# A change to a kernel

A Trainium2 kernel in raw Bass. Each change is traced through the code before it is run; then its result is given, and at the end why.

## The inputs

From the reference program:

~~~python
D_MODEL = 1024
BATCH = 1
SEQ = 256
DEPTH = 2
GRID_W = 64
CTX_LEN = 256
N_MIXERS = 3
N_MOD = 9
D_FF = 2816
MACARON_W = 0.5
NORM_EPS = 1e-6
NEG_INF = -1e9
DA_HEADS = 8
DA_HEAD_DIM = 64
DA_Q_BLOCK = 128
ROPE_BASE = 10000.0
ROPE_PAIRS = DA_HEAD_DIM // 4
NA_HEADS = 16
NA_HEAD_DIM = D_MODEL // NA_HEADS
NA_ROWS = 8
NA_COLS = 16
RW_HEAD = 64
RW_HEADS = D_MODEL // RW_HEAD
RW_DECAY_LORA = 64
RW_AAA_LORA = 64
RW_GATE_LORA = 160
RW_LN_EPS = 64e-5
RMS_EPS = 1e-6
Q_BLOCK = 128
MLA_HEADS = 4
MLA_NOPE = 64
MLA_ROPE = 32
MLA_V = 64
MLA_Q_LORA = 256
MLA_KV_LORA = 128
MLA_WIDTH = MLA_HEADS * MLA_V
ROPE_THETA = 10000.0
GDN_HEADS = 4
GDN_DK = 128
GDN_DV = 128
GDN_CONV = 4
GDN_CHUNK = 64
GDN_WIDTH = GDN_HEADS * GDN_DV
MOBA_HEADS = 4
MOBA_DH = 64
MOBA_BLOCK = 256
MOBA_TOPK = 3
MOBA_WIDTH = MOBA_HEADS * MOBA_DH
T5_BUCKETS = 32
T5_MAX_DIST = 2048
MIX_WIDTH = MLA_WIDTH + GDN_WIDTH + MOBA_WIDTH
IN_COLS = sum(IN_SIZES)
_drawn_inputs = setup_inputs
def setup_inputs(seed=0):
    out = dict(first_inputs(seed))
    for name, value in second_inputs(seed + 1).items():
        if name != "x":
            out[name + "_2"] = value
    return out
def setup_inputs(seed=0):
    import zlib
    import numpy as np
    out = dict(_drawn_inputs(seed))
    spreads = {}
    factors = {'da_subln_g': 3.15,
     'na_rpb': 5.884,
     'norm_w_2': 6.126,
     'mla_q_norm_2': 8.0,
     'mla_kv_norm_2': 8.0,
     'gdn_norm_w_2': 8.0,
     't5_table_2': 3.663,
     'final_norm_w_2': 2.808}
    for name, (base, spread) in spreads.items():
        noise = np.random.default_rng([zlib.crc32(name.encode()), seed]).standard_normal(out[name].shape)
        drawn = base * np.exp(spread * noise) if base else spread * noise
        out[name] = __import__('jax').numpy.asarray(drawn.astype(out[name].dtype))
    for name, factor in factors.items():
        out[name] = (out[name] * factor).astype(out[name].dtype)
    return out
~~~

## The kernel

This version passes the check below. Parts that the changes do not touch are left out, as marked.

~~~python
from contextlib import ExitStack, contextmanager
import numpy as np
import concourse.bass as bass
from concourse import mybir
F32 = mybir.dt.float32
F32R = mybir.dt.float32r
ALU = mybir.AluOpType
ACT = mybir.ActivationFunctionType
AX = mybir.AxisListType
P = 128
D = 1024
DC = D // P
CTX, SEQ = 256, 256
T = CTX + SEQ
TT = T // P
LAYERS = 2
# ... lines 17 to 69 left out
    tok = np.arange(SEQ)
# ... lines 71 to 108 left out
STAT_W = 112
# ... lines 110 to 113 left out
    def up(self, k=1):
        self.n += k
        return self.now()
# ... lines 117 to 122 left out
    def take(self):
        bank = self.first + self.n % self.count
        free = self.n // self.count
        if self.turn is not None:
            free = self.turn + free
        return bank, self.up(), free
# ... lines 129 to 131 left out
        before = [t.n for t, _ in tallies]
# ... lines 133 to 144 left out
def build(nc, A, out, const, tab_dram, rows_dram):
    with ExitStack() as ctx:
        def sb(name, shape):
            return ctx.enter_context(nc.sbuf_tensor(name, shape, F32))
        def sem(name):
            return ctx.enter_context(nc.semaphore(name))
        banks = ctx.enter_context(nc.psum_tensor("banks", [P, 8, 512], F32))
        psum = [banks[:, b, :] for b in range(8)]
        hT = sb("hT", [P, DC, T])
# ... lines 154 to 159 left out
        yT = sb("yT", [P, DC, T])
# ... lines 161 to 164 left out
        vec = sb("vec", [P, 4, P])
# ... lines 166 to 171 left out
        stat = sb("stat", [P, 2, 32])
# ... lines 173 to 209 left out
        bigc = big[:, :].rearrange("p (c t) -> p c t", t=T)
# ... lines 211 to 217 left out
        stage = yT[:, :, :].rearrange("p a b -> p (a b)").rearrange("p (m n) -> p m n", n=D)
# ... lines 219 to 267 left out
        V_C, V_CC, V_NW = 96, 104, 112
        V_FIN, V_SUB, V_Q, V_KV, V_GN = 72, 80, 81, 85, 87
# ... lines 270 to 300 left out
        out_done = sem("out_done")
        gemm_full = sem("gemm_full")
        gemm_free = [sem(f"gemm_free{b}") for b in range(4)]
        small_full = sem("small_full")
# ... lines 305 to 307 left out
        vec_step = sem("vec_step")
        act_step = sem("act_step")
        t5_set = sem("t5_set")
        h_ready = sem("h_ready")
# ... lines 312 to 315 left out
        sq_ready = sem("sq_ready")
        var_ready = sem("var_ready")
# ... lines 318 to 339 left out
        hb_free = [sem(f"hb_free{b}") for b in range(8)]
        hw_full = sem("hw_full")
# ... lines 342 to 378 left out
        hprob_ready = sem("hprob_ready")
        hprobT_ready = sem("hprobT_ready")
        y_taken = sem("y_taken")
        y_scaled = sem("y_scaled")
        v_hyb = sem("v_hyb")
# ... lines 384 to 390 stand in the diff
        p_ready = sem("p_ready")
        v_ready = sem("v_ready")
        on_ready = sem("on_ready")
        block = ctx.enter_context(nc.Block())
        def da_items():
            for h in range(8):
                for t in range(TT):
                    nk = CTX if t < CTX // P else T
                    yield dict(
                        q=[bigc[64 * j:64 * j + 64, h, t * P:t * P + P] for j in range(2)],
                        k=[bigc[64 * j:64 * j + 64, 8 + h, 0:nk] for j in range(2)], nk=nk, scale=0.125,
                        v=[vtok[:, kt, h * P:h * P + P] for kt in range(nk // P)], rows=(0, P), cols=t * P)
        def na_items():
            for p in range(NA_H // 2):
                for t in range(SEQ // P):
                    yield dict(
                        q=[bigc[64 * j:64 * j + 64, p, CTX + t * P:CTX + t * P + P] for j in range(2)],
                        k=[bigc[64 * j:64 * j + 64, 8 + p, :] for j in range(2)], pair=p, tile=t,
# ... lines 409 to 426 left out
        HY_BLOCKS = [5, 7, 6, 14, 4, 3, 0, 11, 1, 9, 8, 2, 15, 13, 12, 10]
# ... lines 428 to 462 left out
        def hy_products():
            plan, uses, full = {}, [0] * 8, dict.fromkeys("wg", 0)
            def take(key, kind, taken, counted=1):
                full[kind] += counted
                plan[key] = (taken, [uses[b] for b in taken], full[kind])
                for b in taken:
                    uses[b] += 1
            for l in range(LAYERS):
                for tok, taken in HY_PE_BANKS:
                    if tok[0] == "W":
                        b = HY_BLOCKS.index(tok[1])
                        if b == 0:
                            take((l, "W", tok[1]), "w", [0, 1])
                            take((l, "W", HY_BLOCKS[1]), "w", [2])
                        elif tok[2] == 0:
                            take((l, "W", tok[1]), "w", [(b + 1) % 2])
                    elif tok[0] == "O":
                        if tok[1] == 0 and tok[2] == 0:
# ... lines 481 to 487 stand in the diff
        HP, HB_USES = hy_products()
        FIN_BANKS = ((0, 1), (7, 2))
        HY_DIAGS = [tok for tok in HY_DVE if tok[0] in ("Di", "Md", "Fd")]
        HY_STATS = [tok for tok in HY_DVE if tok[0] in ("St", "Ms", "Fs")]
        def hy_diag(tok):
            a = {"Di": lambda g, p: (8 * g + 4 * p, 4), "Md": lambda p: (16 + 2 * p, 2), "Fd": lambda p: (24 + 4 * p, 4)}[tok[0]](*tok[1:])
            return (*a, diags[HY_DIAGS.index(tok) % 2])
        HALF_W = STAT_W // 2
# ... lines 496 to 520 left out
            def take(key, bank=None, counted=1):
                nonlocal full, turn
                full += counted
                if bank is None:
                    bank = turn % 2
                    turn += 1
                plan[key] = (bank, uses[bank], full)
                uses[bank] += 1
# ... lines 529 to 545 left out
        GA, GA_USES = da_products()
# ... lines 547 to 563 left out
        NG, NG_USES = na_products()
# ... lines 565 to 587 left out
        def _(sp):
            sp.dma_start(cst[:, 0:FIRST_TABLES], const[:, 0:FIRST_TABLES]).then_inc(const_in, 16)
            def ada_piece(m):
                n, s = HEAD_PIECE[m], HEAD_SLOT[m]
                sp.dma_start(adaw[s], ada_cols[0][:, :, n * ADA_N:(n + 1) * ADA_N]).then_inc(ada_in[s], 16)
            sp.dma_start(stage[:, 0:2, :], A["ctx"][0].rearrange("(m p) n -> p m n", p=P)).then_inc(x_in, 16)
            sp.dma_start(stage[:, 2:4, :], A["x"][0].rearrange("(m p) n -> p m n", p=P)).then_inc(x_in, 16)
            ada_piece(0)
            nblk = Tally()
            def block_in(s, pairs):
                b = nblk.now()
                if not isinstance(b, int) or b >= 2:
                    sp.wait_ge(w_lo, b - 1)
                nblk.up()
                for dst, src in pairs:
                    sp.dma_start(dst, src).then_inc(w_in[s], 16)
            def stream(n, parts):
# ... lines 605 to 609 left out
                if nblk.n == 0:
# ... lines 611 to 614 left out
                    sp.wait_ge(ada_full, 1)
                    ada_piece(4)
                    sp.dma_start(cst[:, FIRST_TABLES:], const[:, FIRST_TABLES:]).then_inc(tables_in, 16)
# ... lines 618 to 637 left out
            for st in run:
# ... lines 639 to 648 left out
                elif st == "da":
                    sp.wait_ge(line_ready, 1)
                    sp.dma_start(tab_dram, tline).then_inc(line_out, 16)
# ... lines 652 to 655 left out
                elif st == "na":
                    w = A["na_w_in"][0].rearrange("(k p) n -> p k n", p=P)
                    base = A["na_rpb"][0, 0, 0, 0:1]
                    def tables(hh, ts=range(2)):
                        for t in ts:
                            into = rawb_in[hh] if hh or t else rawb_first
                            for rr in range(2):
# ... lines 663 to 665 left out
                                sp.dma_start(rawb[t][hh][64 * rr:64 * rr + 64], src).then_inc(into, 16)
                    for b in range(12):
                        block_in(b % 2, columns(w, DC, 256, (D, 0, 2 * D)[b % 3])(b % 2, b // 3))
                        if b == 2:
                            sp.wait_ge(u_ready, U_BEFORE_NA - 2 * DC + 4)
                            tables(0, [0])
                        elif b == 3:
                            sp.wait_ge(u_ready, U_BEFORE_NA)
# ... lines 674 to 676 left out
                        elif b == 9:
                            sp.wait_ge(bias_ready, 2 * HH // 2 - 1)
                            sp.wait_ge(line_out, 16)
                            src = bass.AP(tensor=tab_dram.tensor, offset=tab_dram.offset, ap=[[1, P], [TAB, 5], [1, SEQ]])
                            sp.dma_start(brev[:, :, :], src).then_inc(brev_in, 16)
                    stream(4, columns(A[st + "_w_out"][0].rearrange("(k p) n -> p k n", p=P), DC, 256))
                elif st.startswith("hy"):
                    l = int(st[2])
                    w = A["w_in_2"][l].rearrange("(k p) n -> p k n", p=P)
                    for n, blk in enumerate(HY_BLOCKS):
# ... lines 687 to 692 left out
                        if n == 1:
                            if l == 0:
                                sp.wait_ge(on_ready, 16)
                            else:
                                sp.wait_ge(u_ready, U_BEFORE_HY1)
                            sp.dma_start(wuq, A["mla_w_uq_2"][l].rearrange("(a p) n -> p a n", p=P)).then_inc(mla_in, 16)
                            sp.dma_start(wukv, A["mla_w_ukv_2"][l]).then_inc(mla_in, 16)
                    w = A["w_out_2"][l].rearrange("(k p) n -> p k n", p=P)
# ... lines 701 to 710 stand in the diff
            a = rootR[:, j, t:t + 1]
            return bass.AP(tensor=a.tensor, offset=a.offset, ap=[a.ap[0], [0, P]])
        def wide(ap, m):
            return bass.AP(tensor=ap.tensor, offset=ap.offset, ap=[ap.ap[0], ap.ap[1], [0, m]])
        def shape_of(st):
            return (CTX, [1]) if st in ("ffn11", "na") else (0, [0, 1])
        def triple(st, k):
            return ring3[:, 0 if k == 0 else 1 + k % 2] if st.startswith("ffn") else bigc[:, 3 * k:3 * k + 3, :]
        SUB = {"ffn00": (0, 0), "da": (0, 1), "ffn01": (0, 2), "ffn10": (1, 0), "na": (1, 1), "ffn11": (1, 2)}
        ident, flip, ones, upto = c("ident"), c("flip"), c("ones"), c("upto")
        STEPS = MLA_QK ** -0.5
        @block.tensor
        def _(pe):
            gemm, small, opsum = Banks(0, 4), Banks(4, 2), Banks(6, 2)
            tl = {k: Tally() for k in ("u", "g", "w", "sq", "sum", "diag", "qkv", "v", "probn", "probT", "bias", "on",
                                       "vh", "aa", "ada", "adat", "p", "sq2", "half")}
            mm = nc.tensor.matmul
# ... lines 728 to 765 left out
            def sbank():
                return bank(small, small_free)
            def stats(groups, nt):
                o = sbank()
                for g, parts in enumerate(groups):
                    for t in range(nt):
                        for k, a in enumerate(parts):
                            ins = mm(o[:, g * nt + t:g * nt + t + STAT_W], a[:, t * P:t * P + P], ones[:, 0:STAT_W],
                                     start=(k == 0), stop=(k == len(parts) - 1))
                ins.then_inc(small_full, 1)
# ... lines 776 to 782 left out
            def own_stats():
                o = sbank()
                for k in (4, 5, 6, 7, None):
                    if k is None:
                        pe.wait_ge(sum_ready, tl["sum"].up())
                    else:
                        pe.wait_ge(sq_ready, k + 1)
# ... lines 790 to 794 left out
                ins.then_inc(small_full, 1)
# ... lines 796 to 816 left out
                        unit(0, 2)
                        ada_turn()
                        for e in range(1, 4):
                            unit(e, 2)
                return ins
            def first_sums():
# ... lines 823 to 830 stand in the diff
                spread(SEQ)
            def postnorm(st, c0):
                total, last8 = triple(st, 0), triple(st, DC - 1)
                l, sub = SUB[st]
                assert gemm.n % gemm.count == 0
                def column_sums(b, src, by, first=True, last=True):
                    for t in range((T - c0) // P):
                        a = c0 + t * P
                        ins = mm(psum[b][:, t * P:t * P + STAT_W], src[:, a:a + P], by(a // CTX),
                                 start=first and t == 0, stop=last and t == (T - c0) // P - 1)
                    return ins
                def all_ones(s):
                    return ones[:, 0:STAT_W]
                def one_and_gate2(s):
                    return wide(gate2[:, s, :], HALF_W)
                def gate(s):
                    return wide(coefG[:, 3 * l + sub, DC - 1, s:s + 1], STAT_W)
# ... lines 848 to 852 left out
                pe.wait_ge(sq_ready, tl["sq"].up(DC))
# ... lines 854 to 869 left out
            def product3(o, parts):
                for n, (a, b, wait) in enumerate(parts):
                    if wait is not None:
                        pe.wait_ge(*wait)
                    ins = product_step(o, a, b, n == 0, n == len(parts) - 1)
                return ins
# ... lines 876 to 914 left out
            def da_heads():
# ... lines 916 to 919 left out
                def ga(*key):
                    slot, before, _ = GA[key]
# ... lines 922 to 931 left out
                for n in DA_STEPS:
# ... lines 933 to 965 left out
                    if h is not None:
                        pe.wait_ge(sq_ready, tl["sq"].up())
# ... lines 968 to 1016 left out
            def na_heads():
# ... lines 1018 to 1021 left out
                def unit_bank(m):
                    slot, before, _ = NG["unit", m]
# ... lines 1024 to 1034 left out
                for m in NA_STEPS:
                    g, i = da_unit(m)
                    n, j = divmod(m, 2)
                    if m == NA_TURN:
                        slot, before, _ = NG["turn", m]
# ... lines 1040 to 1103 left out
            def hybrid(l):
# ... lines 1105 to 1112 left out
                def take(*key):
                    taken, uses, _ = HP[(l, *key)]
                    for b, n in zip(taken, uses):
                        if n:
                            pe.wait_ge(hb_free[b], n)
                    return psum[taken[0]]
# ... lines 1119 to 1128 left out
                for tok in HY_PE:
                    kind, *at_ = tok
                    if kind == "W":
# ... lines 1132 to 1134 left out
                        if b == 0:
# ... lines 1136 to 1146 left out
                            ins.then_inc(hw_full, 1)
# ... lines 1148 to 1169 left out
                        if j or width <= P:
                            ins.then_inc(hw_full, 1)
# ... lines 1172 to 1187 left out
                    elif kind in ("Di", "Fd"):
                        _, _, d = hy_diag(tok)
                        pe.wait_ge(hd_ready, l * len(HY_DIAGS) + HY_DIAGS.index(tok) + 1)
                        o = take(*tok)
                        mm(o, ones, d, start=True, stop=True).then_inc(hg_full, 1)
# ... lines 1193 to 1199 left out
                    elif kind == "Cu":
                        pe.wait_ge(gate_set, l + 1)
                        o = take(*tok)
                        mm(o[:, 0:GN], upto, gs[:, 9, :], start=True, stop=True).then_inc(hg_full, 1)
# ... lines 1204 to 1231 left out
                    elif kind == "P":
# ... lines 1233 to 1239 left out
                        taken = HP[(l, *tok)][0]
# ... lines 1241 to 1286 left out
                    elif kind == "Md":
                        _, _, d = hy_diag(tok)
                        pe.wait_ge(hd_ready, l * len(HY_DIAGS) + HY_DIAGS.index(tok) + 1)
                        o = take(*tok)
                        mm(o[:, 0:SEQ], ones, d[:, 0:SEQ], start=True, stop=True).then_inc(hg_full, 1)
# ... lines 1292 to 1312 left out
                    elif kind == "Mv":
# ... lines 1314 to 1317 left out
                        mm(o, ckv[:, t * P:t * P + P], wukv[:, :], start=True, stop=True).then_inc(hg_full, 1)
# ... lines 1319 to 1359 left out
                    elif kind == "Av":
# ... lines 1361 to 1368 left out
                        for kt in range(t + 1):
                            for j in range(2):
                                ins = mm(o[64 * j:64 * j + 64, 0:P], it["v"][j][kt], hprobT[:, i % 2, j, kt, :],
                                         start=(kt == 0), stop=(kt == t))
                        ins.then_inc(hg_full, 1)
                    elif kind == "O":
                        b, j = at_
                        cols = slice(j * P, j * P + P)
                        if b == 0:
                            if j == 0:
                                w["out"] = weights(0, DC, 256)
                                w["two"] = [take("O", 0, c_) for c_ in range(2)]
                            pe.wait_ge(u_ready, u0 + DC + count(0, HY_DVE, "V", 2 * j))
                            for k in (2 * j, 2 * j + 1):
                                for c_ in range(2):
                                    ins = product_step(w["two"][c_][:, 0:SEQ], both(w["out"], k, slice(c_ * P, c_ * P + P)),
                                                       both(u2, k, slice(CTX, T)), k == 0, k == DC - 1)
                            if j == 3:
                                ins.then_inc(hw_full, 1)
                            continue
                        if j == 0:
                            w["out"] = weights(b % 2, DC, 256)
# ... lines 1391 to 1397 stand in the diff
            pe.wait_ge(x_in, 32)
            for k in range(DC):
                if k == 4:
                    pe.wait_ge(vec_in, 16 * 12)
                    o = sbank()
                    for j, r in enumerate((128, 89, 72, 96)):
                        ins = nc.tensor.transpose(o[:, j * P:j * P + r], vraw[0:r, j, :], ident[0:r, 0:r])
                    ins.then_inc(small_full, 1)
                b, _, _ = gemm.take()
                if k >= 4:
                    pe.wait_ge(h_ready, k - 3)
                o = psum[b]
                for t in range(TT):
                    ins = nc.tensor.transpose(o[:, t * P:t * P + P], stage[:, t, k * P:k * P + P], ident)
# ... lines 1412 to 1419 left out
            for st in run:
                c0, streams = shape_of(st)
                if st.startswith("ffn"):
# ... lines 1423 to 1450 left out
                    for part, kc in enumerate((F0, FC - F0)):
# ... lines 1452 to 1459 left out
                        if st == run[0] and part == 1:
# ... lines 1461 to 1464 left out
                            mm(o[0:5, 0:TAB], t5w[:, :], c("hot")[0:33, :], start=True, stop=True).then_inc(small_full, 1)
# ... lines 1466 to 1483 left out
            def final_turn(b):
                pe.wait_ge(fin_in, b + 1)
                for t in range(2):
                    bank_ = FIN_BANKS[b // 2][t]
                    if b % 2 == 0:
                        pe.wait_ge(hb_free[bank_], HB_USES[bank_])
# ... lines 1490 to 1501 left out
        def _(act):
# ... lines 1503 to 1506 left out
            def do(ins, *signals):
                ins.then_inc(act_step, 1)
                act.wait_ge(act_step, own.up())
                for s in signals:
                    act.sem_inc(s, 1)
            A_ = nc.scalar.activation
            def product(pool=None):
                pool = pool or gemm
                b, full, _ = pool.take()
                act.wait_ge(gemm_full if pool is gemm else small_full, full)
                return psum[b], (gemm_free if pool is gemm else small_free)[b - pool.first]
# ... lines 1518 to 1535 left out
            def squares(ks):
                for k in ks:
                    act.wait_ge(h_ready, tl["h"].up())
                    A_(sqx[:, k, :], hT[:, k, :], ACT.Square).then_inc(sq_ready, 1)
            def scaled(l, sub, k, streams, src=None, *free):
                for s in streams:
                    a = slice(s * CTX, s * CTX + SEQ)
                    e = slice((s - streams[0]) * CTX, (s - streams[0]) * CTX + SEQ)
                    do(A_(yT[:, k, a], yT[:, k, a] if src is None else src[:, e], ACT.Copy,
                          scale=coefG[:, 3 * l + sub, k, s:s + 1]), *([*free, gy_ready] if s == streams[-1] else []))
# ... lines 1546 to 1592 left out
            def split_head(k, c0):
                act.wait_ge(head_ready, tl["head"].up())
                A_(uR[:, 0, k, c0:T], bigc[:, k, c0:T], ACT.Copy).then_inc(uh_ready, 1)
            def da_heads():
# ... lines 1597 to 1600 left out
                for n in DA_STEPS:
# ... lines 1602 to 1611 left out
                    if i is not None:
                        slot, _, full = GA["unit", n]
# ... lines 1614 to 1646 left out
            def na_heads():
                negm0, probn0, pv0 = tl["negm"].n, tl["probn"].n, tl["pv"].n
                for m in NA_STEPS:
# ... lines 1650 to 1659 left out
                    if i is not None:
                        slot, _, full = NG["unit", m]
# ... lines 1662 to 1685 left out
                    for p in range(8):
                        if m == max(24 + p, 4 * p + 6):
                            split_head(p, CTX)
# ... lines 1689 to 1691 left out
            def hybrid(l):
                for k in range(DC):
                    act.wait_ge(n_ready, tl["n"].up())
                    A_(uR[:, 0, k, CTX:T], yT[:, k, CTX:T], ACT.Copy).then_inc(uh_ready, 1)
                act.wait_ge(v_hyb, tl["vh"].up())
                items = list(hy_items())
                def product(full_sem, *key):
                    taken, _, full = HP[(l, *key)]
                    act.wait_ge(full_sem, full)
                    return psum[taken[0]], hb_free[taken[0]]
                def by_head(o):
                    return o.rearrange("p (a n) -> p a n", n=P)
                for tok in HY_ACT:
                    kind, *at_ = tok
                    if kind == "Ld":
                        b = at_[0]
                        key = ("W", HY_BLOCKS[b]) if b < 16 else ("O", 0, 1) if b == 16 else ("O", b - 16)
                        act.wait_ge(hw_full, HP[(l, *key)][2])
                        if b == 0:
                            lead_halves()
                        else:
                            lead_next()
                    elif kind == "We":
                        n = at_[0]
                        o, free = product(hw_full, "W", n)
                        frees = [free]
                        o3 = o.rearrange("p (a n) -> p a n", a=2)
                        if n == HY_BLOCKS[0]:
                            o3, frees = banks[:, 0:2, 0:SEQ], [hb_free[0], hb_free[1]]
                        if 3 <= n <= 8:
                            k0 = 2 * (n - 3)
                            do(A_(convin[:, k0:k0 + 2, PAD:PAD + SEQ], o3, ACT.Copy))
                            for k in range(2):
                                a = (l * CONV + CONV - 1) * 12 + k0 + k
                                do(A_(cvo[:, k0 + k, :], o3[:, k, :], ACT.Copy, scale=vec[:, 3, a:a + 1]),
                                   *([*frees, we_done] if k else []))
                        elif n == 0:
                            do(A_(cq, o3, ACT.Copy), free, we_done)
                        elif n == 1:
                            do(A_(ckv, o[:, 0:SEQ], ACT.Copy), free)
                            act.wait_ge(hg_full, HP[l, "St", 0][2])
                            do(A_(half[:, 0, :], cq, ACT.Square))
                            do(A_(half[:, 1, 0:SEQ], ckv, ACT.Square), we_done)
# ... lines 1735 to 1794 left out
                    elif kind == "Mq":
                        p = at_[0]
                        o, free = product(hg_full, *tok)
                        do(A_(mq[0:MLA_QK, 2 * p:2 * p + 2, :], o[0:MLA_QK, :].rearrange("p (a n) -> p a n", a=2), ACT.Copy,
                              scale=STEPS), free, mq_ready)
                    elif kind == "Mk":
                        p = at_[0]
                        o, free = product(hg_full, *tok)
                        do(A_(mk[0:NOPE, 2 * p:2 * p + 2, :], o[0:NOPE, :].rearrange("p (a n) -> p a n", a=2), ACT.Copy),
                           free, mk_ready)
                    elif kind == "Mv":
                        t = at_[0]
                        o, free = product(hg_full, *tok)
                        do(A_(mv[:, t, :].rearrange("p (h n) -> p h n", h=4),
                              o.rearrange("p (h n) -> p h n", h=4)[:, :, NOPE:P], ACT.Copy), free, mv_ready)
                    elif kind == "As":
# ... lines 1811 to 1813 left out
                        if i >= 2:
                            act.wait_ge(hg_full, HP[l, "At", i - 2][2])
# ... lines 1816 to 1819 left out
                    elif kind == "At":
                        i = at_[0]
                        nt = items[i]["tile"] + 1
                        if i >= 2:
                            act.wait_ge(hg_full, HP[l, "Av", i - 2][2])
                        o, free = product(hg_full, *tok)
                        do(A_(hprobT[:, i % 2, :, 0:nt, :], o.rearrange("p (h a n) -> p h a n", h=2, n=P)[:, :, 0:nt, :], ACT.Copy),
# ... lines 1827 to 1832 stand in the diff
                    elif kind == "U":
                        k = at_[0]
                        act.wait_ge(hw_full, HP[l, "W", HY_BLOCKS[-1]][2])
                        if k == 0:
                            act.wait_ge(y_taken, last(l, HY_DVE, *[("Y", i) for i in range(4)]))
                        elif k == 6:
# ... lines 1839 to 1841 left out
                        A_(uR[:, 0, k:k + 2, CTX:T], yc[:, k:k + 2, :], ACT.Copy).then_inc(uh_ready, 1)
            rows = [(0, 0, A["norm_g"].rearrange("l g (c p) -> (l g c) p", p=P)),
# ... lines 1844 to 1848 left out
                    (1, V_FIN, A["final_norm_w_2"].rearrange("(c p) -> c p", p=P)),
# ... lines 1850 to 1881 left out
            for st in run:
# ... lines 1883 to 1893 left out
                if st.startswith("ffn"):
                    w = T - c0
                    one = "p (a n) -> p a n"
                    for part, kc in enumerate((F0, FC - F0)):
# ... lines 1898 to 1900 left out
                        def gate_pair(i, first, last):
                            for s in range(2):
                                o, _ = product()
# ... lines 1904 to 1917 left out
                        with repeat(act, kc // 2 - sum(alone), (gemm, 4), (own, 6 + len(ada)), (tl["g"], 2), (tl["gm"], 2),
                                    (tl["w0"], 32), (tl["w1"], 32), (tl["split"], 2), *ada) as i:
                            ada_load(carries, n0, i)
                            for s in range(2):
                                o, _ = product()
# ... lines 1923 to 1970 left out
                elif st in ("da", "na"):
# ... lines 1972 to 1975 left out
                    for k in range(DC):
# ... lines 1977 to 1981 left out
                        A_(triple(st, k)[:, 0, c0:T], o[:, 0:T - c0], ACT.Square).then_inc(sq_ready, 1)
                        if k == DC - 1:
                            do(A_(yT[:, k, c0:T], o[:, 0:T - c0], ACT.Copy), free, y_copied)
                            lead_columns()
                        else:
                            scaled_and_squares(st, l, sub, k, streams, c0, o, free)
                    last_scaled(l, sub, streams)
                elif st.startswith("hy"):
                    hybrid(int(st[2]))
# ... lines 1991 to 1997 stand in the diff
            def root(n, a=0):
                pool.wait_ge(var_ready, var.up())
                nc.gpsimd.tensor_tensor(stat[:, 1, a:a + n], stat[:, 0, a:a + n], rep(lams[:, 7:8], n)[:, :, 0],
                                        ALU.pow).then_inc(root_ready, 1)
            root(TT, 4)
            for st in run:
# ... lines 2004 to 2007 left out
                if st in SUB:
                    c0 = CTX if st == "na" else c0
# ... lines 2010 to 2020 left out
            pool.wait_ge(var_ready, var.up())
# ... lines 2022 to 2024 left out
        def _(dve):
# ... lines 2026 to 2030 left out
            def do(ins, *signals):
                ins.then_inc(vec_step, 1)
                dve.wait_ge(vec_step, own.up())
                for s in signals:
                    dve.sem_inc(s, 1)
            def product(pool=None):
                pool = pool or gemm
                b, full, _ = pool.take()
                dve.wait_ge(gemm_full if pool is gemm else small_full, full)
                return psum[b], (gemm_free if pool is gemm else small_free)[b - pool.first]
# ... lines 2041 to 2049 left out
            def coef_in(l, sub, ks=slice(0, DC)):
                m = mod[:, l, (3 * sub + 1) * DC:(3 * sub + 2) * DC, :]
                do(stt(coefA[:, 3 * l + sub, ks], m[:, ks], 1.0, wide(v_norm(l, 2 * sub)[:, ks], 2), ALU.add, ALU.mult))
            def coef_out(l, sub):
                m = mod[:, l]
                do(stt(coefG[:, 3 * l + sub], m[:, (3 * sub + 2) * DC:(3 * sub + 3) * DC, :], 1.0 if sub == 1 else 0.5,
                       wide(v_norm(l, 2 * sub + 1), 2)))
            def two_parts(a, nt):
                do(V.tensor_copy(rootR[:, 0, 0:nt], stat[:, 1, a:a + nt]))
                do(V.tensor_tensor(rootR[:, 1, 0:nt], stat[:, 1, a:a + nt], rootR[:, 0, 0:nt].bitcast(F32), ALU.subtract), diag_ready)
            def stt(out_, in0, scalar, in1, op0=ALU.mult, op1=ALU.mult):
                return V.scalar_tensor_tensor(out=out_, in0=in0, scalar=scalar, in1=in1, op0=op0, op1=op1)
            def squares_sum():
                for k in range(1, 4):
                    dve.wait_ge(sq_ready, k + 1)
                    do(V.tensor_tensor(normsum, sqx[:, 0, :] if k == 1 else normsum, sqx[:, k, :], ALU.add))
                tl["sq"].up(DC)
                dve.sem_inc(sum_ready, 1)
            def own_variance():
                o, free = product(small)
                do(V.tensor_scalar(stat[:, 0, 4:4 + TT], o.rearrange("p (t n) -> p t n", n=P)[:, :, 0], 1.0 / D, EPS,
                                   ALU.mult, ALU.add), free, var_ready)
            def pair_variance():
# ... lines 2073 to 2079 stand in the diff
            def norm(to, c0, streams, k, rs):
                if to in SUB:
                    V.tensor_tensor(yT[:, k, c0:T], hT[:, k, c0:T], rs[:, 0:T - c0], ALU.mult).then_inc(n_ready, 1)
                else:
                    scale = vec[:, 0, V_NW + int(to[2]) * DC + k:V_NW + int(to[2]) * DC + k + 1]
                    stt(yT[:, k, CTX:T], hT[:, k, CTX:T], scale, rs[:, CTX - c0:T - c0]).then_inc(n_ready, 1)
            def low(to, streams, k):
                a = slice(CTX * streams[0], T)
# ... lines 2088 to 2090 left out
                V.tensor_tensor(uR[:, 1, k, a], yT[:, k, a], uR[:, 0, k, a].bitcast(F32),
                                ALU.subtract).then_inc(u_ready, len(streams))
            def head_norm(to):
                rs, free = product(small)
                b = tl["split"].n + 1
                def plain(k):
                    do(V.tensor_tensor(yT[:, k, :], hT[:, k, :], rs, ALU.mult))
# ... lines 2098 to 2152 left out
            def residual(st, c0, streams, chunk, to):
# ... lines 2154 to 2231 left out
                def scale(k):
                    if k == DC - 1:
                        dve.wait_ge(gy_ready, tl["gy"].up())
                    V.tensor_tensor(yT[:, k, c0:T], yT[:, k, c0:T], r[:, 0:T - c0], ALU.mult).then_inc(vec_step, 1)
                    scaled.append(own.up())
                def add(k):
                    dve.wait_ge(vec_step, scaled[k])
                    V.tensor_tensor(hT[:, k, c0:T], hT[:, k, c0:T], yT[:, k, c0:T], ALU.add).then_inc(vec_step, 1)
# ... lines 2240 to 2270 left out
            def da_heads():
                items = list(da_items())
                exp0, pv0 = tl["exp"].n, tl["pv"].n
                for n in DA_STEPS:
# ... lines 2275 to 2292 left out
                    if h is not None:
                        slot, _, full = GA["spread", h]
# ... lines 2295 to 2304 left out
                    if i is not None:
                        if i >= 4:
                            slot, _, full = GA["unit", n]
# ... lines 2308 to 2310 left out
                        if j is not None:
                            slot, _, full = GA["rot", n]
# ... lines 2313 to 2320 left out
                    if h is not None:
                        slot, _, full = GA["stats", h]
# ... lines 2323 to 2336 left out
            def na_heads():
# ... lines 2338 to 2356 left out
                for m in NA_STEPS:
# ... lines 2358 to 2381 left out
                    if i is not None:
                        if i >= 4:
                            slot, _, full = NG["unit", m]
# ... lines 2385 to 2401 left out
            def hybrid(l):
# ... lines 2403 to 2415 left out
                def product(full_sem, *key):
                    taken, _, full = HP[(l, *key)]
                    dve.wait_ge(full_sem, full)
                    return psum[taken[0]], hb_free[taken[0]]
# ... lines 2420 to 2428 left out
                def statistics(o, free, means):
# ... lines 2430 to 2432 left out
                    dve.sem_inc(var_ready, 1)
                for tok in HY_DVE:
# ... lines 2435 to 2458 left out
                    elif kind in ("Di", "Fd", "Md"):
# ... lines 2460 to 2462 left out
                        if n >= 2:
                            dve.wait_ge(hg_full, HP[(l, *HY_DIAGS[n - 2])][2])
# ... lines 2465 to 2528 left out
                    elif kind == "Lm":
# ... lines 2530 to 2533 left out
                        else:
                            dve.wait_ge(hg_full, HP[l, "L", m - 1, t][2])
                        do(V.tensor_tensor(LmT[:, a, :], LT[:, a, :], level(m), ALU.mult), lm_ready)
                    elif kind == "P":
                        m, t = at_
                        a = slice(4 * t, 4 * t + 4)
                        taken, _, full = HP[(l, *tok)]
# ... lines 2541 to 2587 left out
                    elif kind == "As":
                        i = at_[0]
                        b, nk = i % 2, items[i]["nk"]
                        o, _ = product(hg_full, *tok)
# ... lines 2592 to 2607 left out
                    elif kind == "V":
                        k = at_[0]
                        dve.wait_ge(uh_ready, tl["uh"].up())
                        V.tensor_tensor(uR[:, 1, k:k + 2, CTX:T], yc[:, k:k + 2, :],
                                        uR[:, 0, k:k + 2, CTX:T].bitcast(F32), ALU.subtract).then_inc(u_ready, 1)
                    elif kind == "Ss":
                        b = at_[0]
                        dve.wait_ge(sq_ready, tl["sq"].up(4 if b == 1 else 2))
                        do(V.tensor_tensor(two(normsum), two(normsum), yT[:, 2 * b:2 * b + 2, CTX:T], ALU.add))
                        if b == 2:
                            tl["sq"].up(2)
                            dve.sem_inc(sum_ready, 1)
# ... lines 2620 to 2635 stand in the diff
            do(V.memset(lams[:, 7:8], -0.5))
            do(V.memset(gate2[:, :, 0], 1.0))
            do(V.memset(t5w[0:32, 4:5], 0.0))
            do(V.memset(t5w[32:33, :], 1.0), t5_set)
            small.up()
            for k in range(DC):
                o, _ = product()
                copy = V.tensor_copy(hT[:, k, :], o[:, :])
                if k < DC - 1:
                    copy.then_inc(h_ready, 1)
                else:
                    do(copy, h_ready)
# ... lines 2648 to 2652 left out
            for l in range(LAYERS):
                do(V.tensor_copy(mod[:, l], wide(vec[:, 1 + l, 0:N_MOD * DC], 2)))
# ... lines 2655 to 2662 left out
            for st in run:
# ... lines 2664 to 2667 left out
                if st.startswith("ffn"):
# ... lines 2669 to 2671 left out
                    for part, kc in enumerate((F0, FC - F0)):
                        ada = [(tl["ada"], 1)] if st in ADA_STAGES else []
                        alone = [c0 > 0 and part == 0, c0 > 0]
                        def gate_pair(i, first, last):
                            for s in range(2):
                                _, free_a = product()
# ... lines 2678 to 2693 left out
                        with repeat(dve, kc // 2 - sum(alone), (gemm, 4), (own, 6 + len(ada)), (tl["silu"], 2), (tl["gh"], 2),
                                    (tl["split"], 2), *ada) as i:
                            for s in range(2):
                                if s and ada:
                                    ada_add()
                                _, free_a = product()
# ... lines 2700 to 2731 left out
                    def add(k):
# ... lines 2733 to 2784 left out
~~~

## The check

Each version is built for the chip and then run in the instruction-level simulator with its race detector on. The run must end, and the outputs must be finite and agree with the reference within bounds. A version can fail by a data race, a semaphore race, a deadlock, NaN or inf, wrong values, a read of memory that it has not written, or a refusal by the build. The simulator fills memory that was never written with NaN and refuses most reads of bytes that still belong to an earlier tile.

## Change 1, to the kernel above

~~~diff
--- before.py
+++ after.py
@@ -384,7 +384,6 @@
         fin_in = sem("fin_in")
         fin_turned = sem("fin_turned")
         last_root = sem("last_root")
-        rows_act = sem("rows_act")
         rows_dve = sem("rows_dve")
         sum_ready = sem("sum_ready")
         sq2_ready = sem("sq2_ready")
@@ -481,7 +480,7 @@
                             for j in range(2):
                                 take((l, "O", 0, j), "w", [j], j)
                         elif tok[1] and tok[2] == 0:
-                            take((l, "O", tok[1]), "w", [(2, 3, 6)[tok[1] - 1]])
+                            take((l, "O", tok[1]), "w", [(2, 3, 6)[tok[1] - 1]], 1 + (tok[1] == 3))
                     else:
                         take((l, *tok), "g", taken, len(taken))
             return plan, uses
@@ -701,10 +700,9 @@
                     for b in range(4):
                         block_in(b % 2, columns(w, DC, 256)(b % 2, b))
             for t in range(2):
-                sp.wait_ge(rows_act, t + 1)
                 sp.wait_ge(rows_dve, t + 1)
-                sp.dma_start(out[0].rearrange("(m p) n -> p m n", p=P)[:, t, :], stage[:, t, :]).then_inc(out_done, 16)
-            sp.wait_ge(out_done, 32)
+                sp.dma_start(out[0].rearrange("(m p) n -> p m n", p=P)[:, t, 512:D], stage[:, t, 512:D]).then_inc(out_done, 16)
+            sp.wait_ge(out_done, 64)
         def rep(ap, m):
             return bass.AP(tensor=ap.tensor, offset=ap.offset, ap=[ap.ap[0], [0, m], ap.ap[1]])
         def column(j, t):
@@ -823,8 +821,15 @@
                 pe.wait_ge(sum_ready, tl["sum"].up())
                 stats([[normsum[:, 0:SEQ], normsum[:, SEQ:2 * SEQ]]], SEQ // P)
             def last_sums():
-                pe.wait_ge(sq_ready, tl["sq"].up(DC))
-                stats([[yT[:, DC - 2, CTX:T], yT[:, DC - 1, CTX:T]]], SEQ // P)
+                o, n = sbank(), tl["sq"].n
+                tl["sq"].up(DC)
+                for k in range(DC - 2, DC):
+                    pe.wait_ge(sq_ready, n + k + 1)
+                    for t in range(SEQ // P):
+                        a = CTX + t * P
+                        ins = mm(o[:, t * P:t * P + STAT_W], yT[:, k, a:a + P], ones[:, 0:STAT_W],
+                                 start=k == DC - 2 and t == 0, stop=k == DC - 1 and t == SEQ // P - 1)
+                ins.then_inc(small_full, 1)
             def prenorm():
                 first_sums()
                 last_sums()
@@ -1391,7 +1396,7 @@
                             w["o"] = take("O", b)
                         ins = product3(w["o"][:, j * SEQ:j * SEQ + SEQ],
                                        [(both(w["out"], k, cols), both(u2, k, slice(CTX, T)), None) for k in range(DC)])
-                        if j:
+                        if j or b == 3:
                             ins.then_inc(hw_full, 1)
             tl["g"].up(2)
             pe.wait_ge(const_in, 16)
@@ -1827,6 +1832,11 @@
                            free, hprobT_ready)
                     elif kind == "Sq":
                         b = at_[0]
+                        if b == 3:
+                            for k in range(2 * b, 2 * b + 2):
+                                act.wait_ge(h_ready, tl["h"].up())
+                                do(A_(yT[:, k, CTX:T], hT[:, k, CTX:T], ACT.Square), sq_ready)
+                            continue
                         act.wait_ge(h_ready, tl["h"].up(2))
                         pair = normsum[:, :].rearrange("p (a n) -> p a n", a=2) if b == 0 else yT[:, 2 * b:2 * b + 2, CTX:T]
                         do(A_(pair, hT[:, 2 * b:2 * b + 2, CTX:T], ACT.Square), sq_ready, sq_ready)
@@ -1991,7 +2001,8 @@
             act.wait_ge(last_root, 1)
             act.wait_ge(fin_turned, 1)
             for t in range(2):
-                do(A_(stage[:, t, 0:512], psum[FIN_BANKS[0][t]], ACT.Copy, scale=stat[:, 1, 6 + t:7 + t]), rows_act)
+                do(A_(stage[:, t, 0:512], psum[FIN_BANKS[0][t]], ACT.Copy, scale=stat[:, 1, 6 + t:7 + t]))
+                act.dma_start(out[0].rearrange("(m p) n -> p m n", p=P)[:, t, 0:512], stage[:, t, 0:512]).then_inc(out_done, 16)
         @block.gpsimd
         def _(pool):
             var = Tally()
@@ -2073,7 +2084,8 @@
                 o, free = product(small)
                 do(V.tensor_scalar(stat[:, 0, 8:10], o[:, 0:2], 1.0 / D, EPS, ALU.mult, ALU.add), free)
                 o, free = product(small)
-                do(stt(stat[:, 0, 6:8], o[:, 0:2], 1.0 / D, stat[:, 0, 8:10], ALU.mult, ALU.add), free, var_ready)
+                do(stt(stat[:, 0, 6:8], o[:, 0:SEQ].rearrange("p (t n) -> p t n", n=P)[:, :, 0], 1.0 / D, stat[:, 0, 8:10],
+                       ALU.mult, ALU.add), free, var_ready)
             def own_parts(c0):
                 dve.wait_ge(root_ready, tl["root"].up())
                 two_parts(4 + c0 // P, (T - c0) // P)
@@ -2620,16 +2632,27 @@
                     elif kind == "Oe":
                         b = at_[0]
                         x = hT[:, 2 * b:2 * b + 2, CTX:T]
-                        if b == 0:
+                        def weighted(k):
+                            if l == LAYERS - 1:
+                                do(V.tensor_scalar(bigc[:, k, CTX:T], hT[:, k, CTX:T], vec[:, 1, V_FIN + k:V_FIN + k + 1], None,
+                                                   ALU.mult))
+                        if b == 3:
+                            taken, _, full = HP[l, "O", b]
+                            for j in range(2):
+                                k = 2 * b + j
+                                dve.wait_ge(hw_full, full - 1 + j)
+                                do(V.tensor_tensor(hT[:, k, CTX:T], hT[:, k, CTX:T], psum[taken[0]][:, j * SEQ:j * SEQ + SEQ],
+                                                   ALU.add), h_ready, *([hb_free[taken[0]]] if j else []))
+                                weighted(k)
+                        elif b == 0:
                             dve.wait_ge(hw_full, HP[l, "O", 0, 1][2])
                             do(V.tensor_tensor(x, x, banks[:, 0:2, 0:SEQ], ALU.add), hb_free[0], hb_free[1], h_ready, h_ready)
                         else:
                             o, free = product(hw_full, "O", b)
                             do(V.tensor_tensor(x, x, two(o), ALU.add), free, h_ready, h_ready)
+                        for k in (2 * b, 2 * b + 1) if b < 3 else ():
+                            weighted(k)
                         if l == LAYERS - 1:
-                            for k in (2 * b, 2 * b + 1):
-                                do(V.tensor_scalar(bigc[:, k, CTX:T], hT[:, k, CTX:T], vec[:, 1, V_FIN + k:V_FIN + k + 1], None,
-                                                   ALU.mult))
                             dve.sem_inc(fin_in, 1)
             dve.sem_inc(g_ready, 2)
             do(V.memset(sc[:, :, :], 0.0), sc_zero)
~~~

### Trace

**Step 1. Hunks.**
- Semaphore `rows_act` is removed.
- `hy_products`: `("O", 3)` (PSUM bank 6) counts 2 on `hw_full`, not 1.
- SP tail: stores `stage[:, t, 512:D]` only, drops the `rows_act` wait, waits `out_done` 64.
- `last_sums`: per-chunk matmuls into one small bank, columns t*128 to t*128+112, waits `sq_ready` n+7 and n+8.
- PE "O": for b == 3, `hw_full` is incremented after j=0 as well as j=1.
- ACT "Sq" b=3: two squares with one `sq_ready` each.
- ACT tail: no `rows_act`, and it issues its own store of columns 0:512.
- `pair_variance`: second product read at columns 0 and 128.
- DVE "Oe": b=3 is split by j; `weighted(k)` writes `bigc`; `fin_in` increments once per b.

**Step 2. Is `rows_act` still used?** Its printed uses were the SP wait and the ACT signal, and both are removed. Left-out lines are unseen. On the printed lines the name is gone consistently.

**Step 3. Output stores.** ACT runs `do(A_(stage[:, t, 0:512] ...))`. `do` waits `act_step`, so the row is complete before `act.dma_start`. SP waits `rows_dve` t+1 and sends columns 512 to 1023. The DRAM and SBUF ranges are disjoint. There are four DMAs at 16 each, making 64. The Trainium skill (DMA page) warns that intermediate counts on a shared semaphore tell nothing, but the only printed wait is for the full 64, which needs every increment. ACT is an allowed DMA issuer. This closes.

**Step 4. `last_sums` accumulation.** k=6,t=0 has start=True, which clears the bank's bits and writes columns 0:112. k=6,t=1 has start=False at columns 128:240, whose bits are clear, so it overwrites. k=7,t=0 and k=7,t=1 add where the bits are set. The last has stop=True, then one `small_full`. Column 0 and column 128 hold the two token tiles' sums of chunks 6 and 7. The reader takes `o[:, 0:SEQ].rearrange("p (t n) -> p t n", n=P)[:, :, 0]`, columns 0 and 128, shape [P,2], matching `stat[:, 0, 8:10]`. The first product keeps columns 0 and 1 from `stats`, and its reader still uses `o[:, 0:2]`. There is one PSUM input and one SBUF input, which is legal.

**Step 5. `sq_ready` counts.** With base n, Sq b=0,1,2 give n+6, and b=3 gives n+7 after k=6 and n+8 after k=7. PE waits n+6+1 = n+7, then n+8. DVE "Ss" takes 4, 2, then 2 more, ending at n+8. Each count maps to its square. `sbank()` now precedes the wait, but it only takes a bank and waits `small_free`; the first write still follows `sq_ready` n+7 and, in `prenorm`, follows `first_sums`' `sum_ready`. ACT work before square 6 and DVE work before `sum_ready` have finished. For other stages some of the producer lines are left out.

**Step 6. `h_ready` counts.** DVE b=3 gives one `h_ready` after k=6's add and one after k=7's. ACT waits `tl["h"].up()` twice. Each chunk's square therefore reads a finished `hT` chunk. `weighted(k)` follows `do`, so its read of `hT[:, k]` comes after the add, and both it and the square only read. `bigc` 6 and 7 are written before `fin_in` rises.

**Step 7. `hw_full` counts.** Let F be the total before ("O",3). The plan records F+2. PE increments once after j=0 (`if j or b == 3`) and once after j=1, reaching F+2. DVE waits `full - 1 + j`: F+1 for j=0, F+2 for j=1. ACT's "Ld" for that block waits F+2, as before meaning the block is finished. Layer 1's values before ("O",3) shift by one in both plan and increments. There is no deadlock here.

**Step 8. What is PE doing when DVE reads after F+1?** Both halves lie in one bank: `(2, 3, 6)[tok[1] - 1]` with tok[1]=3 is 6, and `w["o"] = take("O", b)` is taken once. j=0 writes `psum[6][:, 0:256]`, j=1 writes `psum[6][:, 256:512]`. After j=0's last matmul, PE has j=1's `product3` with every wait tuple `None`, its operands already loaded. The printed lines for j=1 wait for nothing from DVE: `hb_free[6]` is signalled only with j=1's add, and the take waited on it once at j=0.

DVE meanwhile passes `dve.wait_ge(hw_full, full - 1 + j)` with j=0 and runs the add with `psum[taken[0]][:, 0:SEQ]` as input: a VectorE read of bank 6, all 128 partitions.

**Step 9. Does the column split save it?** The bytes are disjoint, and start=True for j=1 clears bits rather than data, so the values of half 0 would survive. The Trainium skill's PSUM page, however, says a TensorE write and a VectorE read in the same bank and quadrant at once raise `PSUM_COLLISION`, disjoint columns included, and that colliding reads mostly return wrong data. It asks for guarding by bank × quadrant, not by address. The eight chunks of j=1, several products each through `product_step`, start as soon as DVE is released, so the windows can overlap. Nothing orders the pair. Before the change, the only signal came after j=1, so DVE entered bank 6 with PE finished there.

**Step 10. Other same-bank suspicions.** "O" block 0 uses banks 0 and 1 and its DVE read waits for both. In `last_sums`, `small_full` comes only after the last matmul, so its reader is alone in the bank. ACT's final reads use `FIN_BANKS[0]`, banks 0 and 1, after `fin_turned`; the printed DVE half belongs to other banks. These do not add a conflict.

Could left-out tokens in `HY_PE` separate ("O",3,0) from ("O",3,1)? The order is not printed, but a separation would need a wait on DVE's first-half add. That add signals `h_ready`, which leads through the square to `sq_ready`; a PE wait on that before j=1 would serialize the very overlap the split aims at.

**Step 11. Weighing.** Semaphore totals, shapes, accumulation flags and the stores all close. One fault stands: PE writes columns 256:512 of bank 6 while VectorE reads columns 0:256 of it, first in layer 0 at "Oe" b=3, again in layer 1. It is met before any output comparison. The forecast is a PSUM bank conflict reported as a data race. The remaining chance of a pass is that the detector compares bytes only.

Verdict before the run: it fails with a data race (chance of passing: 22 in 100).

### Result

The version failed with a data race.

~~~text
PsumBankConflict: PSUM bank conflict (core 0): DVE READ(banks) and the earlier PE WRITE(banks) both use PSUM bank 6, partitions 0-31, and nothing orders them: the earlier instruction is PE instruction #11643 and engine DVE is only synchronized with PE instructions through #11619.
Prior Instruction I-9873 :  PE Matmult out=[dt.float32@banks_set+3328:[[4096, 128], [1, 256]]] in=[dt.float32r@uR_set+3840:[[8192, 128], [1, 256]], dt.float32r@wl_set+3968:[[4096, 128], [1, 128]]] start_tensor_calc=False stop_tensor_calc=True tile_size=(128, 128) tile_position=(0, 0)  update:S[hw_full]++1
Current Instruction I-20873 : DVE TensorTensor wait:S[hw_full]>=20 out=[dt.float32@hT_set+3328:[[4096, 128], [1, 256]]] in=[dt.float32@hT_set+3328:[[4096, 128], [1, 256]], dt.float32@banks_set+3072:[[4096, 128], [1, 256]]] op=AluOpType.add  update:S[vec_step]++1
~~~

## Trying a fix

Steps 8 and 9 found it: the DVE add waiting `hw_full` >= 20 reads `banks_set+3072`, while PE #11643, 24 matmuls past #11619, writes `+3328`, both in bank 6. The halves need separate banks; reserving 7 and 6 in `hy_products` keeps the split and books both releases.

~~~diff
--- before.py
+++ after.py
@@ -481,5 +481,5 @@
                                 take((l, "O", 0, j), "w", [j], j)
                         elif tok[1] and tok[2] == 0:
-                            take((l, "O", tok[1]), "w", [(2, 3, 6)[tok[1] - 1]], 1 + (tok[1] == 3))
+                            take((l, "O", tok[1]), "w", ([2], [3], [7, 6])[tok[1] - 1], 1 + (tok[1] == 3))
                     else:
                         take((l, *tok), "g", taken, len(taken))
@@ -1395,5 +1395,5 @@
                             w["out"] = weights(b % 2, DC, 256)
                             w["o"] = take("O", b)
-                        ins = product3(w["o"][:, j * SEQ:j * SEQ + SEQ],
+                        ins = product3(psum[HP[l, "O", b][0][j if b == 3 else 0]][:, j * SEQ:j * SEQ + SEQ],
                                        [(both(w["out"], k, cols), both(u2, k, slice(CTX, T)), None) for k in range(DC)])
                         if j or b == 3:
@@ -2642,6 +2642,6 @@
                                 k = 2 * b + j
                                 dve.wait_ge(hw_full, full - 1 + j)
-                                do(V.tensor_tensor(hT[:, k, CTX:T], hT[:, k, CTX:T], psum[taken[0]][:, j * SEQ:j * SEQ + SEQ],
-                                                   ALU.add), h_ready, *([hb_free[taken[0]]] if j else []))
+                                do(V.tensor_tensor(hT[:, k, CTX:T], hT[:, k, CTX:T], psum[taken[j]][:, j * SEQ:j * SEQ + SEQ],
+                                                   ALU.add), h_ready, hb_free[taken[j]])
                                 weighted(k)
                         elif b == 0:
~~~

DVE reads bank 7 while PE writes bank 6, and each add releases its own bank. `take` waits for the earlier users of both, and `HB_USES[7]` grows with the plan, so `final_turn(2)` waits for the first add only. `hw_full` is unchanged. The risk is bank 7: its other users stand mostly in left-out lines, and one outside `HP` could conflict. A pass is likely. Chance of passing: 84 in 100.

The patched version passed the check.

The run confirms that separate banks cure the fault. By the printed lines DVE's first add may still run while PE writes the second half, and no hunk of change 1 is taken back. The patch does add order: `take` now also asks for bank 7 before half 0, and later users of bank 7 in the plan, and `final_turn(2)` after them, wait for the first add. "24 matmuls" is a guess at left-out lines; the message counts instructions. `final_turn(2)` does not wait "for the first add only": it also waits for `fin_in` and `hb_free[2]`. The patched version was not run on a chip.

## Why change 1 failed

The deciding rule is from the Trainium skill's PSUM page: guard by bank × quadrant, since a TensorE write collides with a VectorE read there even at disjoint columns. Before the change the only `hw_full` increment for this block followed j=1, which kept PE out of the bank during the read. The fault is real on a chip: by the page an overlap in time raises `PSUM_COLLISION`, and colliding reads mostly get wrong data (this kernel was not run there).

The trace in hindsight. The forecast was right, by the right cause. Steps 8 and 9 decided it.

Step 10 is false at "the printed DVE half belongs to other banks": no DVE line of the final scaling is printed; only `FIN_BANKS = ((0, 1), (7, 2))`, PE's use of it and ACT's use of `FIN_BANKS[0]` are. Step 8's "its operands already loaded" rests on left-out lines.

The result settles step 10's doubt about `HY_PE`: nothing orders the pair. It also settles step 11's doubt that the detector compares bytes only: it compares banks. The pass of the patched version shows no second fault behind the first under this check.

To carry over. When a completion signal is split so that a reader starts on the first half of a PSUM product, check whether the second half is written to the same bank and quadrant. Disjoint columns are no protection there; the halves need separate banks (or quadrants) or an order between them.
